# A change to a kernel

A Trainium2 kernel in raw Bass. Each change is traced through the code before it is run; then its result is given, and at the end why.

## The inputs

From the reference program:

~~~python
D_MODEL = 1024
BATCH = 1
SEQ = 2048
DEPTH = 2
EPS = 1e-6
GLA_HEADS = 4
GLA_DK = 64
GLA_DV = 128
GLA_GATE_RANK = 16
GLA_TAU = 16.0
GLA_CHUNK = 64
GLA_WIDTH = GLA_HEADS * GLA_DV
MLA_HEADS = 4
MLA_Q_RANK = 256
MLA_KV_RANK = 128
MLA_NOPE = 128
MLA_ROPE = 64
MLA_V = 128
MLA_QBLOCK = 128
MLA_WIDTH = MLA_HEADS * MLA_V
ROPE_THETA = 10000.0
SG_GROUPS = 8
SG_WIDTH = 2 * D_MODEL
SG_CHUNK = 128
N_EVEN = (DEPTH + 1) // 2
N_ODD = DEPTH // 2
EVEN_SPLITS = (GLA_HEADS * GLA_DK, GLA_HEADS * GLA_DK, GLA_WIDTH, GLA_GATE_RANK, GLA_GATE_RANK, GLA_WIDTH,
               MLA_Q_RANK, MLA_KV_RANK, MLA_ROPE, MLA_WIDTH)
EVEN_IN = sum(EVEN_SPLITS)
ODD_IN = 3 * SG_WIDTH
kernel_name = "hybrid_gla_mla_gmlp_encoder"
_drawn_inputs = setup_inputs
def setup_inputs(seed: int = 0) -> dict:
    key = jax.random.key(seed)
    ks = jax.random.split(key, 32)
    nrm = lambda k, shape, s: jax.random.normal(k, shape, jnp.float32) * s
    gain = lambda k, shape: 1.0 + nrm(k, shape, 0.02)
    D = D_MODEL
    x = nrm(ks[0], (BATCH, SEQ, D), 1.0)
    c = nrm(ks[1], (BATCH, D), 1.0)
    positions = jnp.arange(SEQ, dtype=jnp.int32)[None, :] + jax.random.randint(ks[2], (BATCH, 1), 0, 1024, jnp.int32)
    return {
        "x": x,
        "c": c,
        "positions": positions,
        "w_mod": nrm(ks[3], (DEPTH, D, 3 * D), 0.5 * D ** -0.5),
        "b_mod": nrm(ks[4], (DEPTH, 3 * D), 0.1),
        "g_pre": gain(ks[5], (DEPTH, D)),
        "g_post": gain(ks[6], (DEPTH, D)),
        "w_in_e": nrm(ks[7], (N_EVEN, D, EVEN_IN), D ** -0.5),
        "gla_w_gate_f": nrm(ks[8], (N_EVEN, GLA_GATE_RANK, GLA_HEADS * GLA_DK), GLA_GATE_RANK ** -0.5),
        "gla_b_gate_f": nrm(ks[9], (N_EVEN, GLA_HEADS * GLA_DK), 0.5),
        "gla_w_gate_b": nrm(ks[10], (N_EVEN, GLA_GATE_RANK, GLA_HEADS * GLA_DK), GLA_GATE_RANK ** -0.5),
        "gla_b_gate_b": nrm(ks[11], (N_EVEN, GLA_HEADS * GLA_DK), 0.5),
        "gla_g_norm": gain(ks[12], (N_EVEN, GLA_DV)),
        "mla_g_q": gain(ks[13], (N_EVEN, MLA_Q_RANK)),
        "mla_w_uq": nrm(ks[14], (N_EVEN, MLA_Q_RANK, MLA_HEADS * (MLA_NOPE + MLA_ROPE)), MLA_Q_RANK ** -0.5),
        "mla_g_kv": gain(ks[15], (N_EVEN, MLA_KV_RANK)),
        "mla_w_ukv": nrm(ks[16], (N_EVEN, MLA_KV_RANK, MLA_HEADS * (MLA_NOPE + MLA_V)), MLA_KV_RANK ** -0.5),
        "w_out_e": nrm(ks[17], (N_EVEN, GLA_WIDTH + MLA_WIDTH, D), (GLA_WIDTH + MLA_WIDTH) ** -0.5),
        "w_in_o": nrm(ks[18], (N_ODD, D, ODD_IN), D ** -0.5),
        "sg_g_norm": gain(ks[19], (N_ODD, SG_WIDTH)),
        "sg_b_norm": nrm(ks[20], (N_ODD, SG_WIDTH), 0.02),
        "sg_w_s": nrm(ks[21], (N_ODD, SG_GROUPS, SG_CHUNK, SG_CHUNK), SG_CHUNK ** -0.5),
        "sg_b_s": 1.0 + nrm(ks[22], (N_ODD, SG_GROUPS, SG_CHUNK), 0.1),
        "w_out_o": nrm(ks[23], (N_ODD, SG_WIDTH, D), SG_WIDTH ** -0.5),
    }
def setup_inputs(seed=0):
    import zlib
    import numpy as np
    out = dict(_drawn_inputs(seed))
    spreads = {}
    factors = {'g_pre': 3.381,
     'g_post': 6.079,
     'gla_g_norm': 8.0,
     'mla_g_q': 8.0,
     'mla_g_kv': 8.0,
     'sg_g_norm': 8.0,
     'sg_b_norm': 8.0,
     'sg_b_s': 2.708}
    for name, (base, spread) in spreads.items():
        noise = np.random.default_rng([zlib.crc32(name.encode()), seed]).standard_normal(out[name].shape)
        drawn = base * np.exp(spread * noise) if base else spread * noise
        out[name] = __import__('jax').numpy.asarray(drawn.astype(out[name].dtype))
    for name, factor in factors.items():
        out[name] = (out[name] * factor).astype(out[name].dtype)
    return out
~~~

## The kernel

This version passes the check below. Parts that the changes do not touch are left out, as marked.

~~~python
from contextlib import ExitStack
import numpy as np
import concourse.bass as bass
from concourse import mybir
F32 = mybir.dt.float32
F32R = mybir.dt.float32r
I32 = mybir.dt.int32
ALU = mybir.AluOpType
ACT = mybir.ActivationFunctionType
AX = mybir.AxisListType.X
ds = bass.ds
P = 128
D = 1024
S = 2048
KD = D // P
NT = S // P
# ... lines 17 to 19 left out
GH, DK, DV, RANK = 4, 64, 128, 16
MH, NOPE, ROPE, MV = 4, 128, 64, 128
# ... lines 22 to 25 left out
LEVELS = [64, 32, 16, 8, 4, 2, 1]
NLV = len(LEVELS)
# ... lines 28 to 30 left out
O_CQ, O_CKV, O_KR, O_MZ = 1568, 1824, 1952, 2016
T_GZ, T_MZ, T_GQ, T_GK, T_GV = 0, 8, 1, 5, 9
T_GA, T_CQ, T_CKV = 16, 17, 19
O_RKR = 2 * RANK
N_TILES = 20
# ... lines 36 to 38 left out
HB = P // 2
C_INVF = C_MASK + NLV * HB
C_N = C_INVF + 3
def emit(nc, a, out):
    def scratch(name, shape):
        return nc.dram_tensor(name, shape, F32, kind="Internal").ap()
    projT = scratch("projT", (N_TILES, P, S))
    cumT = scratch("cumT", (4, P, S))
    mixT = scratch("mixT", (KD, P, S))
# ... lines 48 to 54 stand in the diff
        def sem(name):
            return ctx.enter_context(nc.semaphore(name))
        def at(name, off, shape, dt=F32):
            return nc.alloc_sbuf_tensor_at(name, shape, dt, offset=off)
        K = 1024
        base = (nc.sbuf_base + 63) // 64 * 64
# ... lines 61 to 86 left out
        PS = ctx.enter_context(nc.psum_tensor("PS", [P, 8, 512], F32))
# ... lines 88 to 113 left out
        def mod_rows(sp, l):
            sp.dma_start(gate[:, l, :], a["gpost"][l:l + 1, :].broadcast_to([P, D])).then_inc(s_gp, 16)
# ... lines 116 to 137 left out
        def mod_sum(dve, parts, first, half, k):
            for j, part in enumerate(parts):
# ... lines 140 to 144 left out
                dve.scalar_tensor_tensor(acc, slot, cvec[:, ds(k, 1)], acc, ALU.mult, ALU.add).then_inc(s_macc, 1)
# ... lines 146 to 154 left out
        def mod_end(dve, l):
# ... lines 156 to 159 left out
            if l:
                for bank, m, j in ((1, 1, 0), (2, 1, 1), (3, 0, 0), (4, 0, 1)):
                    g = gate[:, m, j * 512:(j + 1) * 512]
                    dve.tensor_tensor(g, PS[:, bank, :], g, ALU.mult).then_inc(s_mod, 1)
# ... lines 164 to 171 left out
        def norm_load(sp, l, groups):
            src = a["x"] if l == 0 else x1
# ... lines 174 to 205 left out
        def norm_pool_front(pool, g):
# ... lines 207 to 211 left out
            pool.tensor_scalar(small[:, r], small[:, c], 1.0 / D, EPS, ALU.mult, ALU.add).then_inc(s_rs, 1)
# ... lines 213 to 263 left out
        def tile_split(pool, g, h, s):
# ... lines 265 to 268 left out
            pool.tensor_tensor(hi, wraw[:, s, :], zero[:, 0:1].broadcast_to([P, D]), ALU.add).then_inc(s_whi, 1)
            pool.wait_ge(s_whi, g + 1)
            pool.tensor_tensor(lo, wraw[:, s, :], hi.bitcast(F32), ALU.subtract).then_inc(s_wlo, 1)
# ... lines 272 to 278 left out
        def proj_sp(sp):
            def store(i):
                sp.wait_ge(s_pev[1], 4 * i + 8)
                sp.dma_start(projT[ds(2 * i + 1, 1), :, :].rearrange("a p f -> p (a f)"), pev[:, 1, :]
# ... lines 283 to 313 left out
        def proj_act(act):
            def tile(i, func):
# ... lines 316 to 320 left out
                act.dma_start(projT[ds(2 * i, 1), :, :].rearrange("a p f -> p (a f)"), pev[:, 0, :]
# ... lines 322 to 340 left out
        gmask = at("gmask", G0, [P, NLV * HB])
# ... lines 342 to 344 left out
        gtot = at("gtot", G0 + 6 * K + 64, [P, 4, NT])
        gtots = at("gtots", G0 + 6 * K + 320, [P, 4, NT])
        G1 = G0 + 7 * K
        ga = at("ga", G1, [2 * RANK, S])
        greset = at("greset", G1 + 8 * K, [P, S])
        gt1 = at("gt1", G1 + 16 * K, [P, 2, S])
        gt2 = at("gt2", G1 + 32 * K, [P, 2, S])
        gcum = at("gcum", G1 + 48 * K, [P, S])
        kt = at("kt", G1, [P, 2, 2, P])
        et = at("et", G1 + 2 * K, [P, 2, 2, P])
        vt = at("vt", G1 + 4 * K, [P, 2, GH, P])
        vv = at("vv", G1 + 8 * K, [P, 2, GH * DV])
# ... lines 357 to 375 stand in the diff
        qf = at("qf", G2 + 94 * K, [P, 2, 2, 2, P])
        osq = at("osq", G2 + 98 * K, [P, GH * P])
        orr = at("orr", G2 + 100 * K, [P, GH * P])
        og = at("og", G2 + 102 * K, [P, 2, GH, P])
        ocol = at("ocol", G2 + 106 * K, [P, 2, GH])
        s_gc = sem("s_gc")
        s_gm = sem("s_gm")
        s_gl = sem("s_gl")
        s_ga = sem("s_ga")
# ... lines 385 to 388 left out
        def gates_sp(sp):
# ... lines 390 to 392 left out
            for dst, src in ((ga[:, :], projT[T_GA, 0:2 * RANK, :]), (gw2[:, :], a["w2"]), (gb2[:, :], a["b2"]),
                             (ggn[:, :], a["gnorm"]), (gmask[:, :], a["cst"][:, C_MASK:C_INVF])):
                sp.dma_start(dst, src).then_inc(s_gc, 16)
# ... lines 396 to 408 left out
        def gates_act(act):
            act.wait_ge(s_gc, 80)
            act.wait_ge(s_gm, 3)
# ... lines 412 to 423 left out
            act.activation(gtot[:, :, :], gtots[:, :, :], ACT.Exp).then_inc(s_gtot, 1)
        def gates_dve(dve):
            dve.wait_ge(s_pb, 8 + 4 * N_TILES)
            dve.memset(greset[:, :], 1.0).then_inc(s_gm, 1)
            dve.wait_ge(s_gm, 1)
            dve.memset(greset[:, 0:S:P], 0.0).then_inc(s_gm, 1)
            dve.memset(gcum[:, 0:1], 0.0).then_inc(s_gm, 1)
            for n in range(4):
                for tb in range(NB):
# ... lines 433 to 435 left out
                    dve.tensor_scalar(gt2[:, n % 2, tb * 512:(tb + 1) * 512], PS[:, 4 * (n % 2) + tb, :], gb2[:, n:n + 1], 0.0,
                                      ALU.add, ALU.min).then_inc(s_gmin, 1)
                dve.wait_ge(s_gmin, 5 * n + 4)
                dve.wait_ge(s_ga, 6 * n + 6)
                dve.tensor_tensor(gt2[:, n % 2, :], gt2[:, n % 2, :], gt1[:, n % 2, :], ALU.subtract).then_inc(s_gmin, 1)
                dve.wait_ge(s_gmin, 5 * n + 5)
                dve.wait_ge(s_gm, 3)
                if n:
                    dve.wait_ge(s_gst, 16 * n)
                if n == 2:
                    dve.memset(gcum[:, 0:1], 0.0).then_inc(s_gm, 1)
                    dve.wait_ge(s_gm, 4)
                if n < 2:
                    dve.tensor_tensor_scan(gcum[:, :], greset[:, :], gt2[:, n % 2, :], 0.0, ALU.mult, ALU.add
                                           ).then_inc(s_gcum, 1)
                    dve.wait_ge(s_gcum, n + 1)
                    dve.tensor_scalar(gtots[:, n, :], gcum[:, P - 1:S:P], 1.0 / TAU, None, ALU.mult).then_inc(s_gtot, 1)
                else:
                    dve.tensor_tensor_scan(gcum[:, 1:S], gt2[:, n % 2, 0:S - 1], greset[:, 1:S], 0.0, ALU.add, ALU.mult
                                           ).then_inc(s_gcum, 1)
                    dve.wait_ge(s_gcum, 2 * n - 1)
                    dve.tensor_tensor(gtots[:, n, :], gcum[:, P - 1:S:P], gt2[:, n % 2, P - 1:S:P], ALU.add).then_inc(s_gcum, 1)
                    dve.wait_ge(s_gcum, 2 * n)
                    dve.tensor_scalar(gtots[:, n, :], gtots[:, n, :], 1.0 / TAU, None, ALU.mult).then_inc(s_gtot, 1)
# ... lines 460 to 469 left out
        def back_sp(sp):
            sp.wait_ge(s_gst, 64)
            sp.wait_ge(s_gtot, 5)
            with sp.Fori(0, NT // 2) as i:
                for u in range(2):
                    n = 2 * i + u
                    tok = ds(i * (-2 * P) + (NT - 1 - u) * P, P)
                    sp.wait_ge(s_bk, n + 1)
                    sp.wait_ge(s_bt, n + 1)
                    sp.dma_start(kt[:, u, :, :], projT[T_GK:T_GK + 4:2, :, tok].rearrange("h p c -> p h c")).then_inc(s_bl[u], 16)
                    sp.dma_start(et[:, u, :, :], cumT[2:4, :, tok].rearrange("h p c -> p h c")).then_inc(s_bl[u], 16)
                    sp.dma_start(vt[:, u, :, :], projT[T_GV:T_GV + 8:2, :, tok].rearrange("h p c -> p h c")).then_inc(s_bl[u], 16)
# ... lines 482 to 492 left out
        def back_act(act):
# ... lines 494 to 497 left out
            def step(n, i, u):
                act.wait_ge(s_bt, n + 3)
                act.wait_ge(s_bvs[u], i * 16 + 1)
                act.activation(vv[:, u, :], PS[:, 3 * u + 1, :], ACT.Copy).then_inc(s_bv, 1)
                act.wait_ge(s_bv, n + 1 + 1)
                act.dma_start(gla_v[ds(i * -2 + (NT - 1 - u), 1), :, :].rearrange("a p f -> p (a f)"), vv[:, u, :]
                              ).then_inc(s_bvs[u], 16)
                act.wait_ge(s_bs, n * 4 + 4)
                act.dma_start(gla_sb[ds(i * -2 + (NT - 1 - u), 1), :, :].rearrange("a p f -> p (a f)"),
# ... lines 507 to 517 stand in the diff
            dve.memset(st[:, :, :, :], 0.0).then_inc(s_gm, 1)
            dve.wait_ge(s_gm, 5)
            dve.sem_inc(s_bs, 4)
            def weighted(n, i, u):
                dve.wait_ge(s_bx, n + 1)
                dve.wait_ge(s_bt, n + 1)
                dve.tensor_tensor(kb2[:, u, :, :], kt[:, u, :, :], xe[:, u, :, :], ALU.mult).then_inc(s_bk, 1)
            def step(n, i, u):
                dve.wait_ge(s_bt, n + 3)
                dve.tensor_copy(kfT[:, u, :], PS[:, 3 * u, 0:2 * P]).then_inc(s_bkT, 1)
# ... lines 528 to 530 left out
                state_step(dve, st[:, u], st[:, 1 - u], 3 * u + 2, 2, ds(i * -2 + (NT - 1 - u), 1), s_bs)
            back_steps(dve, step, weighted)
        def back_pe(pe):
            pe.wait_ge(s_gmin, 20)
            def turn(n, i, u):
# ... lines 536 to 542 left out
                for p in range(2):
                    pe.transpose(PS[:, 3 * u, p * P:(p + 1) * P], kb2[:, u, p, :], ident[:, :])
                for h in range(GH):
                    mm = pe.transpose(PS[:, 3 * u + 1, h * P:(h + 1) * P], vt[:, u, h, :], ident[:, :])
                mm.then_inc(s_bt, 1)
            def step(n, i, u):
# ... lines 549 to 565 stand in the diff
        s_mkt = sem("s_mkt")
        s_mkT = sem("s_mkT")
        s_mc = sem("s_mc")
        s_ms = sem("s_ms")
        s_mlv = sem("s_mlv")
        s_mm = sem("s_mm")
# ... lines 572 to 583 left out
        def near(tile, d):
            t, q, s = tile
            return (t + d, q + (s + d) // 4, (s + d) % 4)
# ... lines 587 to 592 left out
        def halves(tile, s):
            v = tile.rearrange("p h (b c s) -> p h b c s", c=2, s=s)
            n = P // (2 * s)
            return (v[:, :, :, 0, :], v[:, :, :, 1, :], v[:, :, :, 0, s - 1:s].broadcast_to([P, 2, n, s]),
                    v[:, :, :, 1, 0:1].broadcast_to([P, 2, n, s]))
        def main_sp(sp):
            def load(tile, parts=(0, 1)):
# ... lines 600 to 606 stand in the diff
                    sp.dma_start(m_v[:, s, :], gla_v[ds(t, 1), :, :].rearrange("a p f -> p (a f)")).then_inc(s_ml[s], 16)
                    sp.dma_start(m_s[:, s, :, :].rearrange("p h v -> p (h v)"),
                                 gla_sb[ds(t, 1), :, :].rearrange("a p f -> p (a f)")).then_inc(s_ml[s], 16)
            def store(tile):
                t, q, s = tile
                sp.wait_ge(s_mgz, t + 1)
                sp.dma_start(mixT[0:GH, :, ds(t * P, P)].rearrange("h p c -> p h c"), og[:, s % 2, :, :]
# ... lines 614 to 624 left out
            with sp.Fori(0, NT // 4 - 1) as i:
                for u in range(4):
                    tile = (i * 4 + u, i, u)
                    store(tile)
                    load(near(tile, 4))
            for t in range(NT - 4, NT):
                store((t, t // 4, t % 4))
        def main_act(act):
            def factors(tile):
                t, q, s = tile
                p = s % 2
                act.wait_ge(s_ml[s], q * 112 + 112)
                act.wait_ge(s_mqf, t * 2 + 2)
                act.wait_ge(s_mkf, t + 1)
                act.activation(m_x[:, p, 0, :, :], m_f[:, s, :, :], ACT.Exp, scale=1.0 / TAU).then_inc(s_msx, 1)
                for h in range(2):
                    act.activation(m_x[:, p, 1, h, :], m_e[:, s, h, :], ACT.Exp, bias=gtots[:, 2 + h, ds(t, 1)],
                                   scale=-1.0 / TAU).then_inc(s_msx, 1)
                    act.activation(m_x[:, p, 2, h, :], m_f[:, s, h, :], ACT.Exp, bias=gtots[:, h, ds(t, 1)],
# ... lines 644 to 651 stand in the diff
                act.wait_ge(s_mkt, t + 3)
                act.wait_ge(s_mc, t + 1)
                act.activation(m_kT[:, s % 2, :], PS[:, 6, 0:2 * P], ACT.Copy).then_inc(s_mkT, 1)
            def squares(tile):
                t, q, s = tile
# ... lines 657 to 664 left out
            def across(tile, p):
# ... lines 666 to 668 left out
                for b in range(2):
                    mine = slice(HB * b, HB * b + HB)
                    op = act.activation(attT[mine, s % 2, 2 * p:2 * p + 2, HB * (1 - b):HB * (2 - b)],
                                        PS[mine, 2 * p:2 * p + 2, NLV * HB:P * 4], ACT.Copy)
                op.then_inc(s_mb, 1)
            def step(tile, last):
                turned(tile)
                if not last:
                    factors(near(tile, 1))
                across(tile, 0)
                rstd(near(tile, -1))
                if not last:
                    decays(near(tile, 1))
# ... lines 682 to 688 left out
            decays((1, 0, 1))
            across((0, 0, 0), 1)
            squares((0, 0, 0))
            main_tiles(act, step)
            rstd((NT - 1, NT // 4 - 1, 3))
        def main_dve(dve):
            dve.memset(m_st[:, 0, :, :], 0.0).then_inc(s_gm, 1)
            dve.memset(m_st[:, 1, :, :], 0.0).then_inc(s_gm, 1)
            dve.tensor_scalar(ggn[:, :], ggn[:, :], float(DK) ** -0.5, None, ALU.mult).then_inc(s_gm, 1)
            dve.wait_ge(s_gm, 8)
            def distances(tile):
                t, q, s = tile
                dve.wait_ge(s_ml[s], q * 112 + 112)
                dve.wait_ge(s_mlv, t * 2 + 2)
# ... lines 703 to 724 stand in the diff
                x = tmp_l[:, p, :, :]
                dve.wait_ge(s_mlv, t * 2 + p + 5)
                dve.wait_ge(s_ma, n + 5)
                dve.tensor_tensor(x, PS[:, 2 * p:2 * p + 2, 0:NLV * HB],
                                  gmask[:, :].unsqueeze(1).broadcast_to([P, 2, NLV * HB]), ALU.mult).then_inc(s_mm, 1)
                dve.wait_ge(s_mm, t * 2 + p + 1)
                dve.tensor_tensor(x[:, :, 0:3 * HB], x[:, :, 0:3 * HB], x[:, :, 3 * HB:6 * HB], ALU.add).then_inc(s_ma, 1)
                dve.wait_ge(s_ma, n + 11)
                dve.tensor_tensor(x[:, :, 0:HB], x[:, :, 0:HB], x[:, :, HB:2 * HB], ALU.add).then_inc(s_ma, 1)
                dve.tensor_tensor(x[:, :, 2 * HB:3 * HB], x[:, :, 2 * HB:3 * HB], x[:, :, 6 * HB:7 * HB], ALU.add
# ... lines 735 to 737 left out
                for b in range(2):
                    mine = slice(HB * b, HB * b + HB)
                    dve.tensor_tensor(attT[mine, s % 2, 2 * p:2 * p + 2, mine], x[mine, :, 0:HB], x[mine, :, 2 * HB:3 * HB],
                                      ALU.add).then_inc(s_ma, 1)
            def state(tile):
# ... lines 743 to 746 left out
                state_step(dve, m_st[:, s % 2], m_st[:, 1 - s % 2], 5, 0, ds(t, 1), s_ms)
            def mean(tile):
# ... lines 749 to 751 left out
                dve.tensor_scalar(ocol[:, s % 2, :], PS[:, 7, 0:GH], 1.0 / (DK * DV), EPS, ALU.mult, ALU.add).then_inc(s_mrr, 1)
            def normed(tile):
# ... lines 754 to 756 left out
                dve.scalar_tensor_tensor(og[:, s % 2, :, :].rearrange("p h c -> p (h c)"), PS[:, 4, :], ggn[:, 0:1], orr[:, :],
                                         ALU.mult, ALU.mult).then_inc(s_mog, 1)
            def step(tile, last):
                if not last:
                    distances(near(tile, 1))
                mean(near(tile, -1))
                matrix(tile, 0)
# ... lines 764 to 806 stand in the diff
                pool.tensor_tensor(ocol[:, s % 2, :], ocol[:, s % 2, :], negh[:, 0:GH], ALU.pow).then_inc(s_mrr, 1)
            def gated(tile):
                t, q, s = tile
# ... lines 810 to 828 stand in the diff
        def main_pe(pe):
            pe.wait_ge(s_bs, 4 * NT + 4)
            pe.wait_ge(s_bkT, NT + 1)
            pe.wait_ge(s_bv, NT + 1)
            def turn(tile):
                t, q, s = tile
                pe.wait_ge(s_mkf, t + 3)
                pe.wait_ge(s_mkT, t + 2)
                for p in range(2):
                    mm = pe.transpose(PS[:, 6, p * P:(p + 1) * P], m_kf[:, s % 2, p, :], ident[:, :])
                mm.then_inc(s_mkt, 1)
            def levels(tile, p):
# ... lines 841 to 847 stand in the diff
                    o = (l - 1) % (NLV + 1) * HB
                    for b in range(2):
                        mine = slice(HB * b, HB * b + HB)
# ... lines 851 to 867 stand in the diff
                o = PS[:, 4, h * P:(h + 1) * P]
                if h == 0:
                    pe.wait_ge(s_mog, t + 2)
                    pe.wait_ge(s_mqf, t * 2 + 6)
# ... lines 872 to 879 stand in the diff
                t, q, s = tile
                pe.wait_ge(s_mos, t + 1)
                pe.wait_ge(s_mor, t + 2)
                for h in range(GH):
                    mm = pe.matmul(PS[:, 7, h:h + 1], osq[:, h * P:(h + 1) * P], ones[:, 0:1], start=True, stop=True)
                mm.then_inc(s_mss, 1)
            def spread(tile):
                t, q, s = tile
                pe.wait_ge(s_mrr, t * 2 + 2)
                for h in range(GH):
                    mm = pe.matmul(PS[:, 7, h * P:(h + 1) * P], ocol[:, s % 2, h:h + 1].broadcast_to([P, P]), ident[:, :],
                                   start=True, stop=True)
                mm.then_inc(s_mrb, 1)
            def step(tile, last, first=False):
                if not first:
                    sums(near(tile, -1))
                levels(tile, 1)
                if not first:
                    spread(near(tile, -1))
# ... lines 899 to 901 left out
                if not last:
                    turn(near(tile, 1))
                    levels(near(tile, 1), 0)
# ... lines 905 to 907 left out
            levels((0, 0, 0), 0)
# ... lines 909 to 971 left out
        def rot_sp(sp):
            sp.dma_start(posi[:, :], a["pos"].broadcast_to([P, S])).then_inc(s_rot, 16)
# ... lines 974 to 977 left out
        def latents_sp(sp):
            sp.dma_start(raw5[:, 0:3, :], projT[T_CQ:T_CQ + 3].rearrange("n p c -> p n c")).then_inc(s_pl, 16)
            for k, r in ((3, 0), (4, 1)):
                for half in range(4):
                    src = O_RKR + ROPE // 2 * ((half + r) % 2)
                    sp.dma_start(raw5[half * 32:half * 32 + 32, k, :], projT[T_GA, src:src + 32, :]).then_inc(s_pl, 16)
# ... lines 984 to 986 left out
        def rot_pool(pool):
# ... lines 988 to 995 left out
            pool.tensor_tensor(cosT[:, :], cosT[:, :], mcol[:, 0:1].broadcast_to([P, S]), ALU.mult).then_inc(s_ang, 1)
            pool.wait_ge(s_ang, 2)
            pool.tensor_scalar(turns[:, :], cosT[:, :], float(1 / (2 * np.pi)), magic, ALU.mult, ALU.add).then_inc(s_ang, 1)
            pool.wait_ge(s_ang, 3)
            pool.tensor_scalar(turns[:, :], turns[:, :], -magic, None, ALU.add).then_inc(s_ang, 1)
            for k, c in enumerate((c1, c2, c3)):
                pool.wait_ge(s_ang, 4 + 2 * k)
                pool.tensor_scalar(mturn[:, :], turns[:, :], -c, None, ALU.mult).then_inc(s_ang, 1)
                pool.wait_ge(s_ang, 5 + 2 * k)
                pool.tensor_tensor(cosT[:, :], cosT[:, :], mturn[:, :], ALU.add).then_inc(s_ang, 1)
# ... lines 1006 to 1049 left out
        def latents_pool(pool):
# ... lines 1051 to 1056 left out
            pool.tensor_tensor(raw5[:, 3, :], raw5[:, 3, :], cosT[:, :], ALU.mult).then_inc(s_pk, 1)
            pool.tensor_tensor(raw5[:, 4, :], raw5[:, 4, :], sinT[:, :], ALU.mult).then_inc(s_pk, 1)
            pool.wait_ge(s_pk, NB + 2)
            pool.tensor_tensor(raw5[:, 3, :], raw5[:, 3, :], raw5[:, 4, :], ALU.add).then_inc(s_pk, 1)
            pool.wait_ge(s_ph, 3 * NB + 1)
            pool.tensor_tensor(krl[:, :], raw5[:, 3, :], krh[:, :].bitcast(F32), ALU.subtract).then_inc(s_pk, 1)
        def latents_dve(dve):
            def means(tb):
                dve.wait_ge(s_pss, tb + 1)
                dve.tensor_scalar(rcol[:, tb, 0:4], PS[:, tb % 2, 0:4], 1.0 / QR, EPS, ALU.mult, ALU.add).then_inc(s_pr, 1)
                dve.tensor_scalar(rcol[:, tb, 4:8], PS[:, tb % 2, 4:8], 1.0 / KVR, EPS, ALU.mult, ALU.add).then_inc(s_pr, 1)
            def normed(tb):
                dve.wait_ge(s_prb, tb + 1)
                for k in range(3):
                    dve.scalar_tensor_tensor(raw5[:, k, blk(tb)], raw5[:, k, blk(tb)], mcol[:, 3 + k:4 + k],
                                             PS[:, 2 + 2 * (tb % 2) + k // 2, :], ALU.mult, ALU.mult).then_inc(s_pn, 1)
            def los(tb):
                for k, (hi, lo) in enumerate(((cqh[:, 0, blk(tb)], cql[:, 0, blk(tb)]),
                                              (cqh[:, 1, blk(tb)], cql[:, 1, blk(tb)]), (ckh[:, blk(tb)], ckl[:, blk(tb)]))):
                    dve.wait_ge(s_ph, 3 * tb + k + 1)
                    dve.tensor_tensor(lo, raw5[:, k, blk(tb)], hi.bitcast(F32), ALU.subtract).then_inc(s_plo, 1)
# ... lines 1078 to 1080 left out
            dve.tensor_tensor(wql[:, :, :], wq[:, :, :], wqh[:, :, :].bitcast(F32), ALU.subtract).then_inc(s_pwh, 1)
            dve.tensor_tensor(wkl[:, :, :], wkv[:, :, 0:NOPE], wkh[:, :, :].bitcast(F32), ALU.subtract).then_inc(s_pwh, 1)
# ... lines 1083 to 1093 left out
            for tb in range(NB):
                if tb:
                    dve.wait_ge(s_qr, 128 * tb)
                for r in range(2):
                    n = 6 * tb + 3 * r
                    dve.wait_ge(s_qp, 8 * tb + Q_ROT[r] + 1)
                    dve.tensor_tensor(rst[:, r, :], PS[:, Q_ROT[r], :], cosT[:, blk(tb)], ALU.mult).then_inc(s_qd, 1)
# ... lines 1101 to 1103 left out
                    dve.tensor_tensor(rsw[:, r, :], PS[:, Q_SWAP[r], :], sinT[:, blk(tb)], ALU.mult).then_inc(s_qd, 1)
                    dve.wait_ge(s_qd, n + 2)
                    dve.tensor_tensor(rst[:, r, :], rst[:, r, :], rsw[:, r, :], ALU.add).then_inc(s_qd, 1)
        def latents_pe(pe):
            pe.wait_ge(s_mog, NT + 2)
            pe.wait_ge(s_mb, 2 * NT + 2)
            def sums(tb):
# ... lines 1111 to 1113 left out
                for t in range(4):
                    tok = slice(t * P, (t + 1) * P)
# ... lines 1116 to 1172 left out
        def piece_pe(pe, h, n, bank):
# ... lines 1174 to 1179 left out
            else:
                for t in range(4):
                    tok, o = slice((4 * n - 16 + t) * P, (4 * n - 15 + t) * P), PS[:, bank, t * P:(t + 1) * P]
# ... lines 1183 to 1187 left out
        def piece_act(act, h, n, bank):
            act.wait_ge(s_kp, 8 * h + n + 1)
            act.activation(piece_at(kvh, h, n), PS[:, bank, :], ACT.Copy).then_inc(s_kh, 1)
# ... lines 1191 to 1218 left out
        def attn_pe(pe):
            def scores(h, N, u, banks):
                kh, kl = kvh[h % 2][:, 0, :], kvl[h % 2][:, 0, :]
# ... lines 1222 to 1237 left out
            def shares(I, kl):
                pe.wait_ge(s_dg, I * 2 + 4)
                pe.wait_ge(s_rz, I + 1)
                if kl is not None:
                    pe.wait_ge(s_kl, kl)
# ... lines 1243 to 1245 left out
            def values(h, I, half):
# ... lines 1247 to 1249 left out
                for c in (2 * half, 2 * half + 1):
                    pe.wait_ge(s_lo, I * 8 + 4 + c + 3)
                    for k in range(4 * c, 4 * c + 4):
                        o, tok = PS[:, 6, 0:2 * P], slice(k * P, (k + 1) * P)
# ... lines 1254 to 1339 left out
        def attn_dve(dve):
            def maximum(N, u, b):
                dve.wait_ge(s_S, N * 4 + b + 9)
                dve.tensor_reduce(mx4[:, u, b:b + 1], PS[:, b, :], AX, ALU.max).then_inc(s_nm, 1)
                if b == 3:
# ... lines 1345 to 1347 left out
                    dve.tensor_scalar(nm[:, u:u + 1], mx1[:, u:u + 1], -SM_SCALE, None, ALU.mult).then_inc(s_nm, 1)
            def sums(N, u):
                dve.wait_ge(s_exp, N * 4 + 8)
                dve.wait_ge(s_dg, N + 1)
                dve.tensor_reduce(rsm[:, u:u + 1], rs4[:, u, :], AX, ALU.add).then_inc(s_rinv, 1)
                dve.wait_ge(s_rinv, N * 2 + 1)
                dve.reciprocal(rinv[:, u:u + 1], rsm[:, u:u + 1]).then_inc(s_rinv, 1)
            def los(N, u, c):
                dve.wait_ge(s_hi, N * 4 + c + 1)
                o = slice(4 * c, 4 * c + 4), slice(u * P, (u + 1) * P)
                dve.tensor_tensor(ptl[:, o[0], o[1]], PS[:, 4 + c % 2, :].rearrange("p (k q) -> p k q", k=4),
                                  pth[:, o[0], o[1]].bitcast(F32), ALU.subtract).then_inc(s_lo, 1)
            def outs(I):
                dve.wait_ge(s_rb, I + 2)
                dve.wait_ge(s_mlg, I * 16 + 16)
                dve.tensor_tensor(mzt[:, :], PS[:, 7, 0:2 * P], mzt[:, :], ALU.mult).then_inc(s_rz, 1)
# ... lines 1364 to 1366 left out
                dve.tensor_tensor(ost[:, :], PS[:, 6, 0:2 * P], mzt[:, :], ALU.mult).then_inc(s_oe, 1)
# ... lines 1368 to 1400 left out
        def attn_pool(pool):
            def split(N, I, u):
                pool.wait_ge(s_qi[u], I * 16 + 16)
                pool.wait_ge(s_S, N * 4 + 4)
                pool.tensor_tensor(qsl[:, u, 0:3:2, :], qraw[:, u, :, :],
                                   zero[:, 0:1].unsqueeze(1).broadcast_to([P, 2, P]), ALU.add).then_inc(s_q, 1)
                pool.wait_ge(s_q, N * 3 + 7)
                pool.tensor_tensor(qsl[:, u, 1, :], qraw[:, u, 0, :], qsl[:, u, 0, :].bitcast(F32), ALU.subtract).then_inc(s_q, 1)
# ... lines 1409 to 1412 left out
            def diagonal(N, I, u):
                pool.wait_ge(s_rinv, N * 2 + 2)
                pool.wait_ge(s_rb, I + 1)
                pool.tensor_tensor(diag[:, u, :], ident[:, :], rinv[:, u:u + 1].broadcast_to([P, P]), ALU.mult).then_inc(s_dg, 1)
# ... lines 1417 to 1492 left out
        def tile_loop(eng, step, last=NT):
# ... lines 1494 to 1580 left out
        def out_pool(pool, l, between=None):
            o = O_W[l]
            for k in range(OK[l]):
                c = o_c(l, k)
                pool.wait_ge(s_ofh, o_f(l, O_G) - OK[l] + k + 1)
                pool.tensor_tensor(o["gl"][:, c % 2, :], o["gr"][:, c % 2, :], o["gh"][:, c % 2, :].bitcast(F32),
                                   ALU.subtract).then_inc(s_ofl, 1)
            def split(t, i, u):
                pool.wait_ge(s_ofh, o_f(l, t) + 1)
                pool.tensor_tensor(o["fl"][:, u, :, :], o["f"][:, u % OF[l], :, :], o["fh"][:, u, :, :].bitcast(F32),
                                   ALU.subtract).then_inc(s_ofl, 1)
            def rstd(t, i, u):
                n = NT * l + t
                pool.wait_ge(s_osq, n + 1)
                pool.tensor_tensor(ors[:, u:u + 1], ossq[:, u:u + 1], eps, ALU.add).then_inc(s_or, 1)
# ... lines 1596 to 1611 left out
        def out_dve(dve, l, between=None):
# ... lines 1613 to 1618 left out
            def tile(t, i, u, bank=None):
                n, b = NT * l + t, 4 * u if bank is None else bank
                dve.wait_ge(s_or, n * 2 + 2)
                dve.scalar_tensor_tensor(o["y"][:, u, :], PS[:, b:b + 2, :].rearrange("p b f -> p (b f)"),
                                         ors[:, u:u + 1], gate[:, l, :], ALU.mult, ALU.mult).then_inc(s_oz, 1)
# ... lines 1624 to 1635 left out
        def out_pe(pe, l):
            w = O_W[l]
            for k in range(OK[l]):
# ... lines 1639 to 1641 left out
                for t in range(O_G):
                    tok = slice(t * P, (t + 1) * P)
# ... lines 1644 to 1749 left out
        def v_pe(pe):
            with pe.Fori(0, NV) as n:
                for t in range(NT):
                    pe.wait_ge(s_vev, n * NT + t + 1)
                    tok, o = slice(t * P, (t + 1) * P), PS[:, t % 2, :]
# ... lines 1755 to 1893 left out
        def _(sp):
# ... lines 1895 to 1921 left out
        def _(pool):
# ... lines 1923 to 1942 left out
        def _(act):
# ... lines 1944 to 1973 left out
        def _(dve):
# ... lines 1975 to 2011 left out
        def _(pe):
# ... lines 2013 to 2040 left out
def lay_out(x, c, positions, w_mod, b_mod, g_pre, g_post, w_in_e, gla_w_gate_f, gla_b_gate_f,
# ... lines 2042 to 2050 left out
    kr = O_KR + r(ROPE)
# ... lines 2052 to 2095 left out
~~~

## The check

Each version is built for the chip and then run in the instruction-level simulator with its race detector on. The run must end, and the outputs must be finite and agree with the reference within bounds. A version can fail by a data race, a semaphore race, a deadlock, NaN or inf, wrong values, a read of memory that it has not written, or a refusal by the build. The simulator fills memory that was never written with NaN and refuses most reads of bytes that still belong to an earlier tile.

## Change 1, to the kernel above

~~~diff
--- before.py
+++ after.py
@@ -48,7 +48,7 @@
     q_all = scratch("q_all", (MH * NT, P, 2, P))
     x1 = scratch("x1", (S, D))
     gla_v = scratch("gla_v", (NT, P, GH * DV))
-    gla_sb = scratch("gla_sb", (NT, P, GH * DV))
+    gla_sb = scratch("gla_sb", (NT, P, 2 * DV))
     sg_v = scratch("sg_v", (S, SGW))
     sgT = scratch("sgT", (CT, P, S))
     with ExitStack() as ctx:
@@ -357,19 +357,18 @@
         xe = at("xe", G1 + 12 * K, [P, 2, 2, P])
         kb2 = at("kb2", G1 + 14 * K, [P, 2, 2, P])
         kfT = at("kfT", G1 + 21 * K, [P, 2, 2 * P])
-        st = at("st", G1 + 17 * K, [P, 2, GH, DV])
+        st = at("st", G1 + 17 * K, [P, 2, 2, DV])
         G2 = G1 + 40 * K
-        m_k = at("m_k", G2, [P, 4, 2, P])
-        m_q = at("m_q", G2 + 4 * K, [P, 4, 2, P])
+        m_qk = at("m_qk", G2, [P, 4, 2, 2, P])
         m_f = at("m_f", G2 + 8 * K, [P, 4, 2, P])
         m_e = at("m_e", G2 + 12 * K, [P, 4, 2, P])
         m_v = at("m_v", G2 + 16 * K, [P, 4, GH * DV])
-        m_s = at("m_s", G2 + 24 * K, [P, 4, GH, DV])
+        m_s = at("m_s", G2 + 24 * K, [P, 4, 2, DV])
         m_z = at("m_z", G2 + 32 * K, [P, 4, GH, P])
         m_x = at("m_x", G2 + 40 * K, [P, 2, 3, 2, P])
         m_kf = at("m_kf", G2 + 46 * K, [P, 2, 2, P])
         m_kT = at("m_kT", G2 + 48 * K, [P, 2, 2 * P])
-        m_st = at("m_st", G2 + 50 * K, [P, 2, GH, DV])
+        m_st = at("m_st", G2 + 50 * K, [P, 2, 2, DV])
         xa = at("xa", G2 + 54 * K, [P, 2, 2, NLV, 2, P])
         tmp_l = at("tmp_l", G2 + 82 * K, [P, 2, 2, NLV * HB])
         attT = at("attT", G2 + 90 * K, [P, 2, GH, P])
@@ -507,11 +506,9 @@
                               st[:, u, :, :].rearrange("p h v -> p (h v)")).then_inc(s_bss[u], 16)
             back_steps(act, step, factors)
         def state_step(dve, old, new, bank, pair0, tok, done):
-            for h in range(GH):
-                r = slice(DK * (h % 2), DK * (h % 2) + DK)
-                c = (h // 2) * 2 * DV + (h % 2) * DV
-                dve.scalar_tensor_tensor(new[r, h, :], old[r, h, :], gtot[r, pair0 + h // 2, tok], PS[r, bank, c:c + DV],
-                                         ALU.mult, ALU.add).then_inc(done, 1)
+            for p in range(2):
+                dve.scalar_tensor_tensor(new[:, p, :], old[:, p, :], gtot[:, pair0 + p, tok], PS[:, bank, p * DV:(p + 1) * DV],
+                                         ALU.mult, ALU.add).then_inc(done, 2)
         def back_dve(dve):
             dve.wait_ge(s_gst, 64)
             dve.wait_ge(s_gtot, 4)
@@ -549,17 +546,16 @@
                 pe.wait_ge(s_bkT, n + 1 + 1)
                 pe.wait_ge(s_bv, n + 1 + 1)
                 pe.wait_ge(s_bs, n * 4 + 4)
-                for p in range(2):
-                    mm = pe.matmul(PS[:, 3 * u + 2, p * 2 * DV:(p + 1) * 2 * DV], kfT[:, u, p * P:(p + 1) * P],
-                                   vv[:, u, p * 2 * DV:(p + 1) * 2 * DV], start=True, stop=True)
+                for h in range(GH):
+                    r = slice(DK * (h % 2), DK * (h % 2) + DK)
+                    mm = pe.matmul(PS[r, 3 * u + 2, h // 2 * DV:(h // 2 + 1) * DV], kfT[:, u, h * DK:(h + 1) * DK],
+                                   vv[:, u, h * DV:(h + 1) * DV], start=True, stop=True)
                 mm.then_inc(s_bc, 1)
             back_steps(pe, step, turn)
         s_ml = [sem("s_ml%d" % s) for s in range(4)]
         s_mf = sem("s_mf")
-        s_me = sem("s_me")
         s_mx = sem("s_mx")
         s_mq = sem("s_mq")
-        s_mk = sem("s_mk")
         s_msx = sem("s_msx")
         s_mqf = sem("s_mqf")
         s_mkf = sem("s_mkf")
@@ -600,7 +596,7 @@
                 t, q, s = tile
                 tok = ds(t * P, P)
                 if 0 in parts:
-                    for dst, src in ((m_q, projT[T_GQ:T_GQ + 4:2, :, tok]), (m_k, projT[T_GK:T_GK + 4:2, :, tok]),
+                    for dst, src in ((m_qk[:, :, 0], projT[T_GQ:T_GQ + 4:2, :, tok]), (m_qk[:, :, 1], projT[T_GK:T_GK + 4:2, :, tok]),
                                      (m_f, cumT[0:2, :, tok]), (m_e, cumT[2:4, :, tok]), (m_z, projT[T_GZ:T_GZ + 8:2, :, tok])):
                         sp.dma_start(dst[:, s, :, :], src.rearrange("h p c -> p h c")).then_inc(s_ml[s], 16)
                 if 1 in parts:
@@ -644,8 +640,7 @@
                                    scale=-1.0 / TAU).then_inc(s_msx, 1)
             def decays(tile):
                 t, q, s = tile
-                act.wait_ge(s_mf, t * (2 * NLV) + 2 * NLV)
-                act.wait_ge(s_me, t * (2 * NLV) + 2 * NLV)
+                act.wait_ge(s_mf, t * (4 * NLV) + 4 * NLV)
                 act.activation(xa[:, s % 2], xa[:, s % 2], ACT.Exp, scale=1.0 / TAU).then_inc(s_mx, 1)
             def turned(tile):
                 t, q, s = tile
@@ -703,22 +698,25 @@
                 for l, w in enumerate(LEVELS):
                     left, right, mid, _ = halves(m_f[:, s, :, :], w)
                     ql, qr, _, _ = halves(xa[:, s % 2, 0, l, :, :], w)
-                    kl, _, _, _ = halves(xa[:, s % 2, 1, l, :, :], w)
+                    kl, kr, _, _ = halves(xa[:, s % 2, 1, l, :, :], w)
                     dve.tensor_tensor(qr, right, mid, ALU.subtract).then_inc(s_mf, 1)
                     dve.tensor_tensor(kl, mid, left, ALU.subtract).then_inc(s_mf, 1)
+                    left, right, _, mid = halves(m_e[:, s, :, :], w)
+                    dve.tensor_tensor(ql, mid, left, ALU.subtract).then_inc(s_mf, 1)
+                    dve.tensor_tensor(kr, right, mid, ALU.subtract).then_inc(s_mf, 1)
             def q_states(tile):
                 t, q, s = tile
                 dve.wait_ge(s_msx, t * 5 + 5)
                 dve.wait_ge(s_mo, t + 1)
-                for d in range(2):
-                    dve.tensor_tensor(qf[:, s % 2, d, :, :], m_q[:, s, :, :], m_x[:, s % 2, d, :, :], ALU.mult
-                                      ).then_inc(s_mqf, 1)
-            def q_levels(tile):
-                t, q, s = tile
-                x = xa[:, s % 2, 0, :, :, :].rearrange("p l h c -> p l (h c)")
+                dve.tensor_tensor(qf[:, s % 2].rearrange("p d h c -> p d (h c)"),
+                                  m_qk[:, s, 0].rearrange("p h c -> p (h c)").unsqueeze(1).broadcast_to([P, 2, 2 * P]),
+                                  m_x[:, s % 2, 0:2].rearrange("p d h c -> p d (h c)"), ALU.mult).then_inc(s_mqf, 2)
+            def levels(tile):
+                t, q, s = tile
+                x = xa[:, s % 2].rearrange("p w l h c -> p w l (h c)")
                 dve.wait_ge(s_mx, t + 1)
-                dve.tensor_tensor(x, x, m_q[:, s, :, :].rearrange("p h c -> p (h c)").unsqueeze(1)
-                                  .broadcast_to([P, NLV, 2 * P]), ALU.mult).then_inc(s_mq, 1)
+                dve.tensor_tensor(x, x, m_qk[:, s].rearrange("p w h c -> p w (h c)").unsqueeze(2)
+                                  .broadcast_to([P, 2, NLV, 2 * P]), ALU.mult).then_inc(s_mq, 1)
             def matrix(tile, p):
                 t, q, s = tile
                 n = t * 10 + 5 * p
@@ -764,43 +762,27 @@
                 normed(near(tile, -1))
                 if not last:
                     q_states(near(tile, 1))
-                    q_levels(near(tile, 1))
+                    levels(near(tile, 1))
                 matrix(tile, 1)
                 state(tile)
             distances((0, 0, 0))
             q_states((0, 0, 0))
-            q_levels((0, 0, 0))
+            levels((0, 0, 0))
             distances((1, 0, 1))
             matrix((0, 0, 0), 0)
             q_states((1, 0, 1))
-            q_levels((1, 0, 1))
+            levels((1, 0, 1))
             matrix((0, 0, 0), 1)
             state((0, 0, 0))
             main_tiles(dve, step)
             mean((NT - 1, NT // 4 - 1, 3))
             normed((NT - 1, NT // 4 - 1, 3))
         def main_pool(pool):
-            def distances(tile, levels):
-                t, q, s = tile
-                pool.wait_ge(s_ml[s], q * 112 + 112)
-                pool.wait_ge(s_mlv, t * 2 + 2)
-                for l in levels:
-                    left, right, _, mid = halves(m_e[:, s, :, :], LEVELS[l])
-                    ql, _, _, _ = halves(xa[:, s % 2, 0, l, :, :], LEVELS[l])
-                    _, kr, _, _ = halves(xa[:, s % 2, 1, l, :, :], LEVELS[l])
-                    pool.tensor_tensor(ql, mid, left, ALU.subtract).then_inc(s_me, 1)
-                    pool.tensor_tensor(kr, right, mid, ALU.subtract).then_inc(s_me, 1)
             def k_state(tile):
                 t, q, s = tile
                 pool.wait_ge(s_msx, t * 5 + 5)
                 pool.wait_ge(s_mkt, t + 1)
-                pool.tensor_tensor(m_kf[:, s % 2, :, :], m_k[:, s, :, :], m_x[:, s % 2, 2, :, :], ALU.mult).then_inc(s_mkf, 1)
-            def k_levels(tile):
-                t, q, s = tile
-                x = xa[:, s % 2, 1, :, :, :].rearrange("p l h c -> p l (h c)")
-                pool.wait_ge(s_mx, t + 1)
-                pool.tensor_tensor(x, x, m_k[:, s, :, :].rearrange("p h c -> p (h c)").unsqueeze(1)
-                                   .broadcast_to([P, NLV, 2 * P]), ALU.mult).then_inc(s_mk, 1)
+                pool.tensor_tensor(m_kf[:, s % 2, :, :], m_qk[:, s, 1], m_x[:, s % 2, 2, :, :], ALU.mult).then_inc(s_mkf, 1)
             def rstd(tile):
                 t, q, s = tile
                 pool.wait_ge(s_mrr, t * 2 + 1)
@@ -810,19 +792,12 @@
                 pool.wait_ge(s_mog, t + 3)
                 pool.tensor_tensor(og[:, s % 2, :, :], og[:, s % 2, :, :], m_z[:, s, :, :], ALU.mult).then_inc(s_mgz, 1)
             def step(tile, last):
-                if not last:
-                    distances(near(tile, 1), range(0, 3))
                 rstd(near(tile, -1))
                 if not last:
-                    distances(near(tile, 1), range(3, NLV))
                     k_state(near(tile, 1))
                 gated(near(tile, -1))
-                if not last:
-                    k_levels(near(tile, 1))
             for t in range(2):
-                distances((t, 0, t), range(NLV))
                 k_state((t, 0, t))
-                k_levels((t, 0, t))
             main_tiles(pool, step)
             rstd((NT - 1, NT // 4 - 1, 3))
             gated((NT - 1, NT // 4 - 1, 3))
@@ -841,7 +816,6 @@
                 t, q, s = tile
                 if p == 0:
                     pe.wait_ge(s_mq, t + 1)
-                    pe.wait_ge(s_mk, t + 1)
                 pe.wait_ge(s_mb, t * 2 + p + 1)
                 pe.sem_inc(s_mlb, 1)
                 for l in range(NLV + 1):
@@ -851,17 +825,18 @@
                         its = slice(HB * (1 - b), HB * (2 - b)) if l == 0 else mine
                         for h in range(2):
                             r = slice(DK * h, DK * h + DK)
-                            kk = xa[r, s % 2, 1, l, p, mine] if l < NLV else m_k[r, s, p, mine]
-                            qq = xa[r, s % 2, 0, l, p, its] if l < NLV else m_q[r, s, p, its]
+                            kk = xa[r, s % 2, 1, l, p, mine] if l < NLV else m_qk[r, s, 1, p, mine]
+                            qq = xa[r, s % 2, 0, l, p, its] if l < NLV else m_qk[r, s, 0, p, its]
                             mm = pe.matmul(PS[mine, 2 * p + h, o:o + HB], kk, qq, start=True, stop=True)
                 mm.then_inc(s_mlv, 1)
             def contribution(tile):
                 t, q, s = tile
                 pe.wait_ge(s_mkT, t + 3)
                 pe.wait_ge(s_ms, t * 4 + 4)
-                for p in range(2):
-                    mm = pe.matmul(PS[:, 5, p * 2 * DV:(p + 1) * 2 * DV], m_kT[:, s % 2, p * P:(p + 1) * P],
-                                   m_v[:, s, p * 2 * DV:(p + 1) * 2 * DV], start=True, stop=True)
+                for h in range(GH):
+                    r = slice(DK * (h % 2), DK * (h % 2) + DK)
+                    mm = pe.matmul(PS[r, 5, h // 2 * DV:(h // 2 + 1) * DV], m_kT[:, s % 2, h * DK:(h + 1) * DK],
+                                   m_v[:, s, h * DV:(h + 1) * DV], start=True, stop=True)
                 mm.then_inc(s_mc, 1)
             def outputs(tile, h):
                 t, q, s = tile
@@ -872,8 +847,9 @@
                 pe.wait_ge(s_ma, t * 10 + 5 * (h // 2) + 15)
                 pe.wait_ge(s_mb, t * 2 + h // 2 + 3)
                 pe.matmul(o, m_v[:, s, h * DV:(h + 1) * DV], attT[:, s % 2, h, :], start=True, stop=False)
-                pe.matmul(o, m_st[:, s % 2, h, :], qf[:, s % 2, 0, h // 2, :], start=False, stop=False)
-                mm = pe.matmul(o, m_s[:, s, h, :], qf[:, s % 2, 1, h // 2, :], start=False, stop=True)
+                r = slice(DK * (h % 2), DK * (h % 2) + DK)
+                pe.matmul(o, m_st[r, s % 2, h // 2, :], qf[r, s % 2, 0, h // 2, :], start=False, stop=False)
+                mm = pe.matmul(o, m_s[r, s, h // 2, :], qf[r, s % 2, 1, h // 2, :], start=False, stop=True)
                 if h == GH - 1:
                     mm.then_inc(s_mo, 1)
             def sums(tile):
~~~

### Trace

1. The hunks, in order.
 - `gla_sb` rows shrink from 512 to 256 floats.
 - `st`, `m_s`, `m_st` go from GH to 2 blocks; `m_k` and `m_q` become `m_qk` [P,4,2,2,P] at G2.
 - `state_step`: two 128-partition operations, each incrementing by 2; reads PS cols p*128.
 - `back_pe` step: four M=64 matmuls into bank 3u+2.
 - `s_me` and `s_mk` are removed.
 - `load`: q and k go to `m_qk`.
 - `decays`: one wait, s_mf at 28t+28.
 - DVE `distances` takes over the `m_e` half; `q_states` is one operation; `levels` multiplies both halves of xa.
 - Pool loses distances and k_levels; `k_state` reads m_qk.
 - PE `levels` loses the s_mk wait and reads m_qk.
 - `contribution`: four M=64 matmuls into bank 5.
 - `outputs`: state matmuls use K=64 rows r.

2. Space. m_qk is 4*2*2*128*4 = 8192 B, G2 to G2+8K, where m_f starts. The two old tensors filled exactly that range. m_s (4096 B), m_st (2048 B) and st (2048 B) only shrink. No overlap is created.

3. DMA shapes. `m_qk[:, :, 0]` is [P,4,2,P], so `dst[:, s, :, :]` is [P,2,P] and matches "p h c". For index 1 the address is 1 KiB further in the slot. The store of `st[:, u]` is [P,256], gla_sb row is [P,256], and `m_s[:, s]` flattened is [P,256]. A load still makes 5+2 DMAs = 112, matching `q * 112 + 112`.

4. Head layout. Head h=3: r = 64:128, kfT columns 192:256, which is pair 1's upper half as in the old `p * P` slice. V columns 384:512. Output PS[64:128, bank, 128:256]. `state_step` p=1 reads PS[:, bank, 128:256] with gtot[:, pair0+1]. The old code read gtot[r, pair0+1] for the same rows. h=0 goes to PS[0:64, bank, 0:128], read by p=0. All 128 x 256 elements read are written by the four matmuls, so nothing stale enters.

5. Does `start=True` on h=2 harm h=0's result? Both use quadrants 0 and 1 of one bank. The Trainium skill's PSUM page says `first_mm` clears the bits and leaves the data, and each of these groups is a single matmul. h=0 is complete and keeps its data. Column tiles 0 and 64 write disjoint partitions, which the same page permits within one bank.

6. State counters. s_bs starts at 4 by `dve.sem_inc(s_bs, 4)`. Step n adds 2+2. PE and act wait at 4n+4: 4, 8, and 64 for n=15; the final wait 4*NT+4 = 68 = 4+64. An intermediate 4n+6 satisfies no wait for 4n+8. s_ms waits `t * 4 + 4` keep the same totals. Is an increment of 2 on a compute instruction legal? The overview speaks of compute increments of 1, while the kernel itself uses `sem_inc(…, 4)` as a separate form. The printed text does not settle builder acceptance of `then_inc(…, 2)`; this remains a small residual risk.

7. `distances` on DVE. For w: qr, kl from m_f; ql, kr from m_e with mid the fourth value of `halves`. The removed Pool code had `left, right, _, mid`, ql = mid-left, kr = right-mid: identical. The four outputs cover both halves of both w indices. Increments per tile 4*7 = 28; t=0 waits 28, t=7 waits 224, t=15 waits 448. The count is exact.
 WAR on xa: DVE waits s_mlv at 2t+2. `matrix` waits 2t+p+5 for levels(t,p), so the base is 4 and 2t+2 means tile t-2's levels are complete. m_e arrival is covered by `s_ml[s]`. Both waits precede all four operations.

8. `levels` on DVE. x is [P,2,7,256]; m_qk[:, s] becomes [P,2,256], `unsqueeze(2)` gives [P,2,1,256], broadcast to match. w=0 is q in both, w=1 is k in both. Three free dimensions, the same number as the half operands. It waits s_mx ≥ t+1, after the whole Exp in `decays`. Its single increment on s_mq covers both halves, so PE's `s_mq, t + 1` replaces the s_mk wait fully. Both SBUF inputs start at partition 0, so no quadrant hang arises.

9. `q_states`: qf[:, s%2] as [P,2,256], q broadcast over d, m_x[:, s%2, 0:2] as [P,2,256]. It adds 2, so s_mqf remains 2 per tile; waits 2t+2 and 2t+6 are unchanged and even. m_x[.,0] and m_x[.,1] are covered by s_msx 5t+5.

10. Pool without its distances. `k_state` reads m_qk[:, s, 1] with no direct s_ml wait. s_msx 5t+5 comes from act's `factors`, which itself waited `s_ml[s]` at q*112+112; the load is therefore ordered. m_kf reuse stays under s_mkt t+1. `gated` reads m_z after s_mog from DVE, which also waited s_ml[s] in distances. Closed.

11. Slot reuse by SP. load(t+4) follows s_mgz. That follows gated(t), hence normed(t), hence outputs(t). m_e is now read by DVE distances(t), before s_mf, decays(t), levels(t), PE levels(t), and the attention that outputs(t) needs. m_qk readers are DVE levels, q_states, PE levels and Pool k_state, the last earlier on Pool and consumed by turn(t). The exact place of `outputs` and `contribution` in PE's step is left out, but the change does not move them.

12. Deadlock. DVE step t: distances(t+1) needs s_mlv 2t+4, which is levels(t-1). levels(t+1) needs decays(t+1), which needs 28 increments already issued and factors(t+1), whose mkf wait t+2 is k_state(t-1). Act issues decays(t+1) after across(t,0), which needs matrix(t,0), earlier on DVE. No cycle. Prologue: DVE levels(1) needs decays(1), issued by act before across(0,1); DVE has already issued distances(1) and matrix(0,0). Pool runs k_state(0) and k_state(1) with nothing else in front. Last trip: no near(tile,1) work remains on either side.

13. `outputs` operands. m_st[r, s%2, h//2] is [64,128] and qf[r, ., 0, h//2] is [64,128], same start partition. The omitted rows multiplied zeros of the old tensor, so the sum is unchanged. The first matmul starts the group with all 128 columns of output; later ones add.

14. Row tiles in bank 4. Head 0 runs full, rows 0:64, rows 0:64; head 1 runs full, rows 64:128, rows 64:128. The PSUM page warns that different row tiles writing one bank x quadrant together raise a collision. Can head 0's last matmul overlap head 1's second? The full-height matmul of head 1 stands between them and occupies both row groups, and the TensorE page has matmuls start and complete in program order. Within one head the row tile is constant, and the full matmul shares its rows. The pattern of PE `levels`, which gives each row half its own bank (`2 * p + h`), shows the hazard applies only to adjacent halves. A detector that compares row tiles pairwise without the intervening matmul would still flag it; nothing printed shows that.

15. Weighing. Values, counts, shapes and orders all close. Riskiest access: the K=64 accumulations into bank 4, closed by `attT` matmul with `start=True` over all rows between the halves. The increment by 2 is the second residual. The forecast is a pass, with a data race as the main alternative.

Verdict before the run: it passes the check (chance of passing: 78 in 100).

### Result

The version failed with a data race.

~~~text
PsumBankConflict: PSUM bank conflict (core 0): PE WRITE(PS) and the earlier PE WRITE(PS) both use PSUM bank 4, partitions 0-31, and nothing orders them: the earlier instruction is PE instruction #2333 and engine PE is only synchronized with PE instructions through #2294. PSUM collision: two Tensor Engine matmuls from different row tiles (stationary operands at SBUF partitions 0 and 64, tiling mode 64x128) write the same PSUM bank quadrant (partitions 0-127 and 0-127) without ordering. The PE array runs different row tiles of one tiling mode concurrently; on trn2 this is NRT error 1004 (PSUM_COLLISION) at 4 or more fp32 columns per matmul and silently wrong sums at 1-2 columns.
Prior Instruction I-8213 :  PE Matmult out=[dt.float32@PS_set+2048:[[4096, 128], [1, 128]]] in=[dt.float32@qf_104_set+256:[[1024, 64], [1, 128]], dt.float32@m_s_95_set:[[1024, 64], [1, 128]]] start_tensor_calc=False stop_tensor_calc=True tile_size=(64, 128) tile_position=(0, 0) 
Current Instruction I-8217 :  PE Matmult out=[dt.float32@PS_set+2176:[[4096, 128], [1, 128]]] in=[dt.float32@qf_104_set+65536:[[1024, 64], [1, 128]], dt.float32@m_st_100_set+32768:[[512, 64], [1, 128]]] start_tensor_calc=False stop_tensor_calc=False tile_size=(64, 128) tile_position=(64, 0) 
~~~

## Trying a fix

Step 14 named this hazard but trusted program order. I-8213 is head 0's `m_s` matmul, row tile 0; I-8217 is head 1's `m_st` matmul, row tile 64. Both write bank 4. A completion wait must order each change of row half; `s_mog` already orders head 3 before head 0.

~~~diff
--- before.py
+++ after.py
@@ -556,4 +556,5 @@
         s_mf = sem("s_mf")
         s_mx = sem("s_mx")
+        s_mrow = sem("s_mrow")
         s_mq = sem("s_mq")
         s_msx = sem("s_msx")
@@ -849,8 +850,12 @@
                 pe.matmul(o, m_v[:, s, h * DV:(h + 1) * DV], attT[:, s % 2, h, :], start=True, stop=False)
                 r = slice(DK * (h % 2), DK * (h % 2) + DK)
+                if h:
+                    pe.wait_ge(s_mrow, t * (GH - 1) + h)
                 pe.matmul(o, m_st[r, s % 2, h // 2, :], qf[r, s % 2, 0, h // 2, :], start=False, stop=False)
                 mm = pe.matmul(o, m_s[r, s, h // 2, :], qf[r, s % 2, 1, h // 2, :], start=False, stop=True)
                 if h == GH - 1:
                     mm.then_inc(s_mo, 1)
+                else:
+                    mm.then_inc(s_mrow, 1)
             def sums(tile):
                 t, q, s = tile
~~~

Heads 0, 1 and 2 add three counts per tile to `s_mrow`; heads 1, 2 and 3 wait for 3t+1, 3t+2 and 3t+3, so each half finishes before the other writes bank 4. Every increment is already issued, so no cycle arises. The left-out calls likely run heads in ascending order. One semaphore replaces the two removed. A later fault hidden by this one is the main risk; a pass is likely. Chance of passing: 86 in 100.

The patched version passed the check.

The run confirms that completion waits between heads remove the conflict and that no other fault shows; the patched version was not run on a chip. The patch cures the fault and keeps the whole change. The forecast guessed the order of left-out calls, and its sentence on `s_mog` rests in part on the waits of `normed`, which are left out. "A completion wait must order" is too strong: full-height state matmuls, as before the change, also avoid the pair.

## Why change 1 failed

The deciding rule is in the message and on the Trainium skill's PSUM page: different row tiles of one tiling mode may run together, and software must order their writes to one bank and quadrant. Different columns do not help.

Before the change, the state matmuls in `outputs` were full height, so bank 4 had no two row tiles.

Half tiles that overlap in one bank and quadrant collide on a chip. Whether the full-height matmul between them holds the second back on silicon was not run.

The trace in hindsight. Step 14 went wrong. It picked out exactly the reported pair, then closed it with "The full-height matmul of head 1 stands between them and occupies both row groups".

That assumed an intervening matmul counts as ordering. The TensorE page's program-order statement stands beside its picture of overlapping row tiles, and the PSUM page leaves synchronisation between row tiles to software. Matmuls that start and complete in program order can still overlap. In `outputs` of the failing version, the printed waits are on `s_mog`, `s_mqf`, `s_ma` and `s_mb`, and the only printed increment, `s_mo`, follows the last head, so no printed wait is for a PE completion between heads.

The step also read PE `levels`, with its bank `2 * p + h`, as proof that only adjacent halves matter. It shows only that the row halves are kept in separate banks. Step 15 repeats the false closure. The last sentence of step 14 had named what the checker then did.

The doubt in step 6 about an increment of 2 is answered: the patched version leaves `then_inc(done, 2)` unchanged and passes.

To carry over. When full-height matmuls are cut to row slices, list every pair of different row tiles that writes one PSUM bank and quadrant. Where the two share one tiling mode, order them with a wait that follows the earlier one's completion or an explicit drain, or avoid the pair, as by giving each row tile its own bank. Do not take a full-height matmul in between as that order.
